# Interleaved operand projections and weight order for the C-layer head pairs

A Trainium2 kernel in raw Bass, reviewed for correctness before it was run.

## The reference

~~~python
import math
import jax, jax.numpy as jnp
from jax import lax
import numpy as np
D_MODEL = 1024
BATCH = 1
SEQ = 1024
DEPTH = 4
DEC_BATCH = 1
DEC_SEQ = 32
PAST_LEN = 512
CHUNK = 64
N_MIXERS = 3
Q_BLOCK = 128
EPS = 1e-6
NEG = -1e30
MIX_W = D_MODEL
MEM_TOKENS = 256
MEM_HEADS = 4
MEM_HEAD_DIM = 64
MEM_W = MEM_HEADS * MEM_HEAD_DIM
BRANCH_W = MIX_W - MEM_W
GATE_W = MIX_W
A_HEADS = 12
A_HEAD_DIM = 64
A_BAND_CHUNKS = 8
A_PAST_ROWS = A_BAND_CHUNKS * CHUNK
A_REL_CLIP = 128
B_HEADS = 6
B_HEAD_DIM = 64
B_V_DIM = 2 * B_HEAD_DIM
C_HEADS = 12
C_NOPE = 64
C_ROPE = 32
C_V = 64
C_Q_LORA = 384
C_KV_LORA = 256
ROPE_BASE = 10000.0
N_A = (DEPTH + 2) // 3
N_B = (DEPTH + 1) // 3
N_C = DEPTH // 3
IN_A = 3 * A_HEADS * A_HEAD_DIM + MEM_W + GATE_W
IN_B = 2 * B_HEADS * 2 * B_HEAD_DIM + B_HEADS * B_V_DIM + MEM_W + GATE_W
IN_C = C_Q_LORA + C_KV_LORA + C_ROPE + MEM_W + GATE_W
kernel_name = "hybrid_chunk_stream_encoder_step"
def _rmsnorm(x, g):
    xf = x.astype(jnp.float32)
    y = xf * lax.rsqrt(jnp.mean(xf * xf, axis=-1, keepdims=True) + EPS)
    return (y * g.astype(jnp.float32)).astype(x.dtype)
def _past_pos(rows):
    return PAST_LEN - rows + jnp.arange(rows)
def _chunk_mask(q_pos, k_pos):
    return (k_pos[None, :] // CHUNK) <= (q_pos[:, None] // CHUNK)
def _sweep_queries(fn, q_pos, *qs):
    T = q_pos.shape[0]
    nb = T // Q_BLOCK
    to_blocks = lambda a: jnp.moveaxis(a.reshape((a.shape[0], nb, Q_BLOCK) + a.shape[2:]), 1, 0)
    out = lax.map(lambda args: fn(*args), (q_pos.reshape(nb, Q_BLOCK),) + tuple(to_blocks(a) for a in qs))
    out = jnp.moveaxis(out, 0, 1)
    return out.reshape((out.shape[0], T) + out.shape[3:])
def _rope(x, pos):
    d = x.shape[-1]
    half = d // 2
    inv = jnp.exp(-math.log(ROPE_BASE) * jnp.arange(half, dtype=jnp.float32) * 2.0 / d)
    ang = pos.astype(jnp.float32)[:, None] * inv[None, :]
    ang = ang.reshape((1, ang.shape[0]) + (1,) * (x.ndim - 3) + (half,))
    cos, sin = jnp.cos(ang), jnp.sin(ang)
    x1 = x[..., :half].astype(jnp.float32)
    x2 = x[..., half:].astype(jnp.float32)
    return jnp.concatenate([x1 * cos - x2 * sin, x2 * cos + x1 * sin], axis=-1).astype(x.dtype)
def _band_attend(q, k, v, q_pos, k_pos, rel_bias):
    s = jnp.einsum('bqhd,bkhd->bhqk', q, k, preferred_element_type=jnp.float32) * (A_HEAD_DIM ** -0.5)
    rel = jnp.clip(q_pos[:, None] - k_pos[None, :], -A_REL_CLIP, A_REL_CLIP) + A_REL_CLIP
    bias = jnp.moveaxis(rel_bias[rel], -1, 0).astype(jnp.float32)
    qc = q_pos[:, None] // CHUNK
    kc = k_pos[None, :] // CHUNK
    valid = (k_pos[None, :] >= 0) & (kc <= qc) & (kc >= qc - A_BAND_CHUNKS)
    p = jax.nn.softmax(jnp.where(valid, s + bias, NEG), axis=-1)
    return jnp.einsum('bhqk,bkhd->bqhd', p, v.astype(jnp.float32))
def _mixer_a(u, pos, rel_bias, past):
    B, T, _ = u.shape
    hd = A_HEADS * A_HEAD_DIM
    q, k, v = (u[..., n * hd:(n + 1) * hd].reshape(B, T, A_HEADS, A_HEAD_DIM) for n in range(3))
    if past is None:
        nc = T // CHUNK
        band = A_PAST_ROWS + CHUNK
        pad = ((0, 0), (A_PAST_ROWS, 0), (0, 0), (0, 0))
        kp, vp = jnp.pad(k, pad), jnp.pad(v, pad)
        qc = jnp.moveaxis(q.reshape(B, nc, CHUNK, A_HEADS, A_HEAD_DIM), 1, 0)
        def one_chunk(args):
            c, qb = args
            start = c * CHUNK
            kb = lax.dynamic_slice_in_dim(kp, start, band, axis=1)
            vb = lax.dynamic_slice_in_dim(vp, start, band, axis=1)
            q_pos = start + jnp.arange(CHUNK)
            k_pos = start - A_PAST_ROWS + jnp.arange(band)
            return _band_attend(qb, kb, vb, q_pos, k_pos, rel_bias)
        o = lax.map(one_chunk, (jnp.arange(nc), qc))
        o = jnp.moveaxis(o, 0, 1).reshape(B, T, hd)
        keep = min(A_PAST_ROWS, T)
        new = (k[:, T - keep:], v[:, T - keep:])
    else:
        ck, cv = past
        kk = jnp.concatenate([ck, k], axis=1)
        vv = jnp.concatenate([cv, v], axis=1)
        k_pos = jnp.concatenate([_past_pos(ck.shape[1]), pos])
        o = _band_attend(q, kk, vv, pos, k_pos, rel_bias).reshape(B, T, hd)
        new = (k, v)
    return o.astype(u.dtype), new
def _mixer_b(u, pos, lam_p, sub_g, lam_init, past):
    B, T, _ = u.shape
    qk_w = B_HEADS * 2 * B_HEAD_DIM
    q = u[..., :qk_w].reshape(B, T, B_HEADS, 2, B_HEAD_DIM)
    k = u[..., qk_w:2 * qk_w].reshape(B, T, B_HEADS, 2, B_HEAD_DIM)
    v = u[..., 2 * qk_w:].reshape(B, T, B_HEADS, B_V_DIM)
    lp = lam_p.astype(jnp.float32)
    lam = jnp.exp(jnp.sum(lp[0] * lp[1])) - jnp.exp(jnp.sum(lp[2] * lp[3])) + lam_init
    slopes = jnp.exp2(-8.0 * jnp.arange(1, B_HEADS + 1, dtype=jnp.float32) / B_HEADS)
    if past is None:
        kk, vv, k_pos = k, v, pos
    else:
        ck, cv = past
        kk = jnp.concatenate([ck, k], axis=1)
        vv = jnp.concatenate([cv, v], axis=1)
        k_pos = jnp.concatenate([_past_pos(ck.shape[1]), pos])
    def attend(q_pos, qb):
        s = jnp.einsum('bqhid,bkhid->bihqk', qb, kk, preferred_element_type=jnp.float32) * (B_HEAD_DIM ** -0.5)
        dist = jnp.abs(q_pos[:, None] - k_pos[None, :]).astype(jnp.float32)
        s = jnp.where(_chunk_mask(q_pos, k_pos), s - slopes[:, None, None] * dist[None], NEG)
        p = jax.nn.softmax(s, axis=-1)
        p_diff = p[:, 0] - lam * p[:, 1]
        return jnp.einsum('bhqk,bkhe->bqhe', p_diff, vv.astype(jnp.float32))
    o = _sweep_queries(attend, pos, q) if past is None else attend(pos, q)
    o = _rmsnorm(o, sub_g) * (1.0 - lam_init)
    return o.reshape(B, T, B_HEADS * B_V_DIM).astype(u.dtype), (k, v)
def _mixer_c(u, pos, q_norm_g, kv_norm_g, w_uq, w_ukv, past):
    B, T, _ = u.shape
    cq = u[..., :C_Q_LORA]
    ckv = u[..., C_Q_LORA:C_Q_LORA + C_KV_LORA]
    kr = u[..., C_Q_LORA + C_KV_LORA:C_Q_LORA + C_KV_LORA + C_ROPE]
    q = (_rmsnorm(cq, q_norm_g) @ w_uq).reshape(B, T, C_HEADS, C_NOPE + C_ROPE)
    q_nope, q_rope = q[..., :C_NOPE], _rope(q[..., C_NOPE:], pos)
    lat = _rmsnorm(ckv, kv_norm_g)
    kr = _rope(kr, pos)
    if past is None:
        lat_all, kr_all, k_pos = lat, kr, pos
    else:
        cl, cr = past
        lat_all = jnp.concatenate([cl, lat], axis=1)
        kr_all = jnp.concatenate([cr, kr], axis=1)
        k_pos = jnp.concatenate([_past_pos(cl.shape[1]), pos])
    kv = (lat_all @ w_ukv).reshape(B, lat_all.shape[1], C_HEADS, C_NOPE + C_V)
    k_nope, v = kv[..., :C_NOPE], kv[..., C_NOPE:]
    scale = (C_NOPE + C_ROPE) ** -0.5
    def attend(q_pos, qn, qr):
        s = (jnp.einsum('bqhd,bkhd->bhqk', qn, k_nope, preferred_element_type=jnp.float32)
             + jnp.einsum('bqhd,bkd->bhqk', qr, kr_all, preferred_element_type=jnp.float32)) * scale
        p = jax.nn.softmax(jnp.where(_chunk_mask(q_pos, k_pos), s, NEG), axis=-1)
        return jnp.einsum('bhqk,bkhd->bqhd', p, v.astype(jnp.float32))
    o = _sweep_queries(attend, pos, q_nope, q_rope) if past is None else attend(pos, q_nope, q_rope)
    return o.reshape(B, T, C_HEADS * C_V).astype(u.dtype), (lat, kr)
def _mem_attend(mq, mk, mv):
    s = jnp.einsum('bqhd,bmhd->bhqm', mq, mk, preferred_element_type=jnp.float32) * (MEM_HEAD_DIM ** -0.5)
    p = jax.nn.softmax(s, axis=-1)
    return jnp.einsum('bhqm,bmhd->bqhd', p, mv.astype(jnp.float32))
def _trunk(x, pos, mem_k, mem_v, past, norm_g, final_g, w_out, w_in_a, rel_bias_a, w_in_b, lambda_b,
           subln_g_b, w_in_c, q_norm_g_c, kv_norm_g_c, w_uq_c, w_ukv_c):
    new_a, new_b, new_c = [], [], []
    B, T, _ = x.shape
    for i in range(DEPTH):
        kind, j = i % N_MIXERS, i // N_MIXERS
        h = _rmsnorm(x, norm_g[i])
        u = h @ (w_in_a, w_in_b, w_in_c)[kind][j]
        n_mix = u.shape[-1] - MEM_W - GATE_W
        mix_u, mq, gate = u[..., :n_mix], u[..., n_mix:n_mix + MEM_W], u[..., n_mix + MEM_W:]
        if kind == 0:
            lp = None if past is None else (past[0][j], past[1][j])
            br, st = _mixer_a(mix_u, pos, rel_bias_a[j], lp)
            new_a.append(st)
        elif kind == 1:
            lp = None if past is None else (past[2][j], past[3][j])
            lam_init = 0.8 - 0.6 * math.exp(-0.3 * i)
            br, st = _mixer_b(mix_u, pos, lambda_b[j], subln_g_b[j], lam_init, lp)
            new_b.append(st)
        else:
            lp = None if past is None else (past[4][j], past[5][j])
            br, st = _mixer_c(mix_u, pos, q_norm_g_c[j], kv_norm_g_c[j], w_uq_c[j], w_ukv_c[j], lp)
            new_c.append(st)
        mo = _mem_attend(mq.reshape(B, T, MEM_HEADS, MEM_HEAD_DIM), mem_k[i], mem_v[i]).reshape(B, T, MEM_W)
        y = jnp.concatenate([br.astype(x.dtype), mo.astype(x.dtype)], axis=-1) * jax.nn.silu(gate)
        x = x + y @ w_out[i]
    return _rmsnorm(x, final_g), new_a, new_b, new_c
def setup_inputs(seed: int = 0) -> dict:
    key = jax.random.key(seed)
    ks = jax.random.split(key, 32)
    nrm = lambda k, shape, s: jax.random.normal(k, shape, jnp.float32) * s
    a_rows = min(A_PAST_ROWS, PAST_LEN)
    return {
        "x_prompt": nrm(ks[0], (BATCH, SEQ, D_MODEL), 1.0),
        "x_sample": nrm(ks[1], (DEC_BATCH, DEC_SEQ, D_MODEL), 1.0),
        "cache_a_k": nrm(ks[2], (N_A, DEC_BATCH, a_rows, A_HEADS, A_HEAD_DIM), 1.0),
        "cache_a_v": nrm(ks[3], (N_A, DEC_BATCH, a_rows, A_HEADS, A_HEAD_DIM), 1.0),
        "cache_b_k": nrm(ks[4], (N_B, DEC_BATCH, PAST_LEN, B_HEADS, 2, B_HEAD_DIM), 1.0),
        "cache_b_v": nrm(ks[5], (N_B, DEC_BATCH, PAST_LEN, B_HEADS, B_V_DIM), 1.0),
        "cache_c_lat": nrm(ks[6], (N_C, DEC_BATCH, PAST_LEN, C_KV_LORA), 1.0),
        "cache_c_rope": nrm(ks[7], (N_C, DEC_BATCH, PAST_LEN, C_ROPE), 1.0),
        "cache_mem_k": nrm(ks[8], (DEPTH, DEC_BATCH, MEM_TOKENS, MEM_HEADS, MEM_HEAD_DIM), 1.0),
        "cache_mem_v": nrm(ks[9], (DEPTH, DEC_BATCH, MEM_TOKENS, MEM_HEADS, MEM_HEAD_DIM), 1.0),
        "mem_prompt": nrm(ks[10], (BATCH, MEM_TOKENS, D_MODEL), 1.0),
        "norm_g": 1.0 + nrm(ks[11], (DEPTH, D_MODEL), 0.02),
        "final_g": 1.0 + nrm(ks[12], (D_MODEL,), 0.02),
        "mem_norm_g": 1.0 + nrm(ks[13], (DEPTH, D_MODEL), 0.02),
        "w_mem_kv": nrm(ks[14], (DEPTH, D_MODEL, 2 * MEM_W), D_MODEL ** -0.5),
        "w_out": nrm(ks[15], (DEPTH, MIX_W, D_MODEL), MIX_W ** -0.5),
        "w_in_a": nrm(ks[16], (N_A, D_MODEL, IN_A), D_MODEL ** -0.5),
        "rel_bias_a": nrm(ks[17], (N_A, 2 * A_REL_CLIP + 1, A_HEADS), 0.2),
        "w_in_b": nrm(ks[18], (N_B, D_MODEL, IN_B), D_MODEL ** -0.5),
        "lambda_b": nrm(ks[19], (N_B, 4, B_HEAD_DIM), 0.1),
        "subln_g_b": 1.0 + nrm(ks[20], (N_B, B_V_DIM), 0.02),
        "w_in_c": nrm(ks[21], (N_C, D_MODEL, IN_C), D_MODEL ** -0.5),
        "q_norm_g_c": 1.0 + nrm(ks[22], (N_C, C_Q_LORA), 0.02),
        "kv_norm_g_c": 1.0 + nrm(ks[23], (N_C, C_KV_LORA), 0.02),
        "w_uq_c": nrm(ks[24], (N_C, C_Q_LORA, C_HEADS * (C_NOPE + C_ROPE)), C_Q_LORA ** -0.5),
        "w_ukv_c": nrm(ks[25], (N_C, C_KV_LORA, C_HEADS * (C_NOPE + C_V)), C_KV_LORA ** -0.5),
    }
def reference(x_prompt, x_sample, cache_a_k, cache_a_v, cache_b_k, cache_b_v, cache_c_lat, cache_c_rope,
              cache_mem_k, cache_mem_v, mem_prompt, norm_g, final_g, mem_norm_g, w_mem_kv, w_out, w_in_a,
              rel_bias_a, w_in_b, lambda_b, subln_g_b, w_in_c, q_norm_g_c, kv_norm_g_c, w_uq_c, w_ukv_c):
    Bp = mem_prompt.shape[0]
    mem_k_p, mem_v_p = [], []
    for i in range(DEPTH):
        mkv = _rmsnorm(mem_prompt, mem_norm_g[i]) @ w_mem_kv[i]
        mem_k_p.append(mkv[..., :MEM_W].reshape(Bp, MEM_TOKENS, MEM_HEADS, MEM_HEAD_DIM))
        mem_v_p.append(mkv[..., MEM_W:].reshape(Bp, MEM_TOKENS, MEM_HEADS, MEM_HEAD_DIM))
    weights = (norm_g, final_g, w_out, w_in_a, rel_bias_a, w_in_b, lambda_b, subln_g_b,
               w_in_c, q_norm_g_c, kv_norm_g_c, w_uq_c, w_ukv_c)
    pos_p = jnp.arange(x_prompt.shape[1])
    y_prompt, na_p, nb_p, nc_p = _trunk(x_prompt, pos_p, mem_k_p, mem_v_p, None, *weights)
    pos_s = PAST_LEN + jnp.arange(x_sample.shape[1])
    past = (cache_a_k, cache_a_v, cache_b_k, cache_b_v, cache_c_lat, cache_c_rope)
    y_sample, na_s, nb_s, nc_s = _trunk(x_sample, pos_s, cache_mem_k, cache_mem_v, past, *weights)
    stk = lambda lst, n: jnp.stack([s[n] for s in lst])
    return (y_prompt, y_sample,
            stk(na_p, 0), stk(na_p, 1), stk(na_s, 0), stk(na_s, 1),
            stk(nb_p, 0), stk(nb_p, 1), stk(nb_s, 0), stk(nb_s, 1),
            stk(nc_p, 0), stk(nc_p, 1), stk(nc_s, 0), stk(nc_s, 1),
            jnp.stack(mem_k_p), jnp.stack(mem_v_p))
_drawn_inputs = setup_inputs
def setup_inputs(seed=0):
    import zlib
    import numpy as np
    out = dict(_drawn_inputs(seed))
    spreads = {}
    factors = {'cache_c_rope': 3.151,
     'final_g': 2.891,
     'mem_norm_g': 2.871,
     'rel_bias_a': 4.475,
     'subln_g_b': 8.0,
     'q_norm_g_c': 8.0,
     'kv_norm_g_c': 2.719}
    for name, (base, spread) in spreads.items():
        noise = np.random.default_rng([zlib.crc32(name.encode()), seed]).standard_normal(out[name].shape)
        drawn = base * np.exp(spread * noise) if base else spread * noise
        out[name] = __import__('jax').numpy.asarray(drawn.astype(out[name].dtype))
    for name, factor in factors.items():
        out[name] = (out[name] * factor).astype(out[name].dtype)
    return out
~~~

## The kernel before

This version passed the check below.

Parts that the change does not touch are left out, as marked.

~~~python
import math
from contextlib import ExitStack
import numpy as np
import concourse.bass as bass
from concourse import mybir
F32 = mybir.dt.float32
F32R = mybir.dt.float32r
ALU = mybir.AluOpType
ACT = mybir.ActivationFunctionType
D = 1024
KT = D // 128
SEQ, DEC, PAST = 1024, 32, 512
TOK = SEQ + DEC
KEYS = TOK + PAST
MEMT = 256
CHUNK_TOK = TOK // 3
CHUNK_KEY = KEYS // 4
DEPTH, CHUNK = 4, 64
BAND = 640
EPS = 1e-6
NEG = -1e30
Q_LORA, KV_LORA, ROPE = 384, 256, 32
SCALE_64 = 64.0 ** -0.5
SCALE_C = 96.0 ** -0.5
KINDS = "ABCA"
LAM_INIT = 0.8 - 0.6 * math.exp(-0.3 * 1)
PASSES = ((0, 0), (0, 1), (1, 0))
PV_PASSES = ((0, 0), (1, 0), (0, 1))
G_NORM, G_FINAL, G_MEM, G_SUB, G_Q, G_KV = 0, 32, 40, 72, 73, 76
N_GAINS = 78
PROB = 4928
# ... lines 32 to 44 left out
class Job:
    def __init__(self, n, kind, layer, index, tile):
        self.n, self.kind, self.layer, self.index, self.tile = n, kind, layer, index, tile
        self.v_turned, self.sides = [], {}
        self.units = units_of(self)
class Side:
    def __init__(self, n, weight, k_tiles, what, a, cols, dst, job, chunk, chunks, bank):
        self.n, self.weight, self.k_tiles, self.what = n, weight, k_tiles, what
        self.a, self.cols, self.dst, self.job = a, cols, dst, job
        self.chunk, self.chunks, self.bank = chunk, chunks, bank
# ... lines 55 to 72 left out
def prompt_chunks(kind, spans):
    both = [b for b in range(spans[0][0], spans[1][1]) if all(x <= b < y for x, y in spans)]
    alone = [[b for b in range(x, y) if b not in both] for x, y in spans]
    column = lambda b, t: 128 * (b - spans[t][0])
    chunks = []
    if kind == "B":
        listed = [(b, (0, 1)) for b in both] + [(b, (t,)) for t in range(2) for b in alone[t]]
        for c in range(0, len(listed), 2):
            cells, mults = [], []
            for i, (b, ts) in enumerate(listed[c:c + 2]):
                cells += [(0, t, b, 128, column(b, t), 256 * i + 128 * t) for t in ts]
                mults.append((0, b, 128, 256 * i + 128 * ts[0], 128 * ts[0], 128 * len(ts)))
# ... lines 85 to 100 left out
    for cells, mults in chunks:
        rects = []
        for at in sorted(x[5] for x in cells):
            if rects and rects[-1][1] + rects[-1][2] == at:
                rects[-1] = (128, rects[-1][1], rects[-1][2] + 128)
            else:
                rects.append((128, at, 128))
        out.append(Chunk(cells, rects, mults))
    return out
def decoded_unit(job):
    kind = job.kind
    if kind == "M":
        segs, keys = [(MEMT, 0, MEMT)], [(2, 128), (3, 128)]
    else:
        segs, keys = [(TOK, 0, PAST), (SEQ, PAST, DEC)], [(8 + i, 128) for i in range(4)] + [(12, DEC)]
    full = sum(n == 128 for _, n in keys)
    lanes = 1 if kind == "B" else 2
    cells, mults = [], []
    for i, (b, n) in enumerate(keys):
        for lane in range(lanes):
            at = DEC * (full * lane + i) if n == 128 else DEC * (full * lanes + lane)
            cells.append((lane, 0, b, n, 128 * i, at))
            mults.append((lane, b, n, at, 256 * lane, DEC))
    rects = [(128, 0, DEC * full * lanes)]
    if len(keys) > full:
        rects.append((DEC, DEC * full * lanes, DEC * lanes))
    tiles = [Tile(SEQ, DEC, segs, 384 if kind == "B" else 0)]
    return Unit(job, 4, tiles, [Chunk(cells, rects, mults)], SEQ, DEC)
def units_of(job):
    out = []
    for g in (0, 1, 2, 3) if job.kind == "M" else (1, 2, 0, 3):
        tiles, spans = prompt_tiles(job.kind, g)
        out.append(Unit(job, g, tiles, prompt_chunks(job.kind, spans), 256 * g, 256))
    return out + [decoded_unit(job)]
V_TURNS = {"M": [(0, [0, 128, 256, 384], 128)]}
V_TURNS["A"] = V_TURNS["B"] = [(0, [0, 128, 256, 384], 128), (4, [512, 640, 768, 896], 128), (12, [SEQ], DEC)]
V_TURNS["C"] = V_TURNS["A"] + [(8, [TOK, TOK + 128, TOK + 256, TOK + 384], 128)]
THIRDS, QUARTERS, KEY_QUARTERS = (token_chunks(TOK, CHUNK_TOK), token_chunks(TOK, TOK // 4),
                                  token_chunks(KEYS, CHUNK_KEY))
OPERANDS = {
    "M": [("mq", KT, THIRDS)],
    "A": [("q", KT, THIRDS), ("k", KT, THIRDS), ("v", KT, THIRDS)],
    "C": [("uqe", 3, THIRDS), ("uqo", 3, QUARTERS), ("ck", 2, KEY_QUARTERS), ("cv", 2, KEY_QUARTERS)],
}
OPERANDS["B"] = OPERANDS["A"]
BESIDE = {"M": (1, 1, 1, 0, 0), "A": (2, 1, 3, 2, 1), "B": (2, 1, 3, 2, 1), "C": (3, 3, 5, 3, 1)}
class Plan:
    def __init__(self):
        self.order = []
        self.weights = []
        self.sides = []
        self.jobs = []
        self.n_units = self.n_turns = self.n_pairs = self.n_scores = self.n_phases = 0
        self.bank_held = {0: None, 1: None}
        self.score_bank = {0: None, 1: None}
        self.unit_before = self.unit_done = None
        self.stored = None
        self.last_job = {}
        self.last_side = {}
        self.sum_turns = {}
    def phase(self, name, **more):
        more["before"] = dict(turns=self.n_turns, scores=self.n_scores, unit=self.unit_done,
                              side=self.sides[-1] if self.sides else None)
        self.order.append(("phase", self.n_phases, name, more))
        self.n_phases += 1
    def weight(self, source, index, k_tiles, late=False):
        n = len(self.weights)
        self.weights.append((source, index, k_tiles, late))
        return n
    def used(self, *weights):
        for w in weights:
            if w + 2 < len(self.weights) and not self.weights[w + 2][3]:
                self.split(w + 2)
    def split(self, n):
        self.order.append(("wsplit", n))
        if n + 2 < len(self.weights) and not self.weights[n + 2][3]:
            self.order.append(("wload", n + 2))
    def job(self, kind, layer, index, tile):
        j = Job(len(self.jobs), kind, layer, index, tile)
        j.before = self.jobs[-1] if self.jobs else None
        j.stored_before = self.stored
        if kind in "AB":
            self.stored = j
        self.last_job[layer] = j
        self.jobs.append(j)
        for u in j.units:
            u.n = self.n_units
            self.n_units += 1
            u.before = self.unit_before
            self.unit_before = u
            at = 0 if u.n % 2 == 0 else PROB - u.size
            u.at = []
            for t in u.tiles:
                u.at.append((at, at + t.width))
                at += 2 * t.width
            assert u.before is None or u.size + u.before.size <= PROB
        return j
    def side(self, weight, k_tiles, what, a, cols, dst, job, chunk, chunks, bank):
        s = Side(len(self.sides), weight, k_tiles, what, a, cols, dst, job, chunk, chunks, bank)
        s.before, s.unit_before = self.bank_held[bank], self.unit_done
        self.bank_held[bank] = s
        self.sides.append(s)
        return s
    def operand_sides(self, job, bank_of):
        out = []
        for what, kt, chunks in OPERANDS[job.kind]:
            w = job.operand_weights[what]
            job.sides[what] = [self.side(w, kt, what, a, n, None, job, c, len(chunks), bank_of(len(out) + c))
                               for c, (a, n) in enumerate(chunks)]
            out += job.sides[what]
        return out
    def part(self, s, part, parts):
        self.order.append(("part", s, part, parts))
        if part == parts - 1 and s.chunk == s.chunks - 1 and s.what != "mem":
            if s.what in ("k", "v"):
                self.order.append((s.what + "store", s.job))
            self.last_side[s.weight] = s
            self.used(s.weight)
    def scores(self, u, t):
        tile = u.tiles[t]
        n = self.n_scores
        self.n_scores += 1
        banks = (0, 1) if tile.width > 512 else (t % 2,)
        found = [self.score_bank[b] for b in banks if self.score_bank[b] is not None]
        for b in banks:
            self.score_bank[b] = n
        tile.n, tile.after, tile.at = n, max(found) if found else None, 512 * banks[0]
        self.order.append(("S", u, t))
    def times_v(self, u, c):
        if c == 0:
            u.o_before = self.bank_held[0]
            self.bank_held[0] = u
        self.order.append(("pv", u, c))
    def turn(self, u, c):
        u.chunks[c].a, u.chunks[c].p = self.n_turns, self.n_pairs
        self.n_turns += 1
        self.n_pairs += 1
        self.order.append(("turn", u, c))
    def v_turn(self, job, v):
        job.v_turned.append(self.n_turns)
        self.n_turns += 1
        self.order.append(("vt", job, v))
    def memory(self, layer, t):
        self.part(self.side(None, KT, "mem", 0, MEMT, 4 * layer + t, None, t, 4, t % 2), 0, 1)
    def sum_of_squares(self, u):
        u.sum_turn = self.n_turns
        self.sum_turns[self.n_turns] = u
        self.n_turns += 1
        self.order.append(("bsum", u))
    def stream(self, jobs, late=()):
        order = self.order
        first = jobs[0]
        beside = {}
        for j, nxt in zip(jobs, jobs[1:]):
            count = BESIDE[nxt.kind]
# ... lines 256 to 266 left out
        order += [("N", units[0], 0), ("N", units[0], 1)]
        listed = []
        for i, u in enumerate(units):
            nxt = units[i + 1] if i + 1 < len(units) else None
            sides = []
            if u.n in beside:
                job, a, n = beside[u.n]
                if a == 0:
                    listed = self.operand_sides(job, lambda c: 1)
                sides = listed[a:a + n]
            if late and u is jobs[-1].units[0]:
                order += [("wload", w) for w in late]
            self.unit(u, u.before if i else None, nxt, sides, jobs)
            if u is jobs[-1].units[2]:
                for w in late:
# ... lines 282 to 285 left out
        if last.job.kind == "B":
            self.sum_of_squares(last)
            order.append(("bmul", last))
    def unit(self, u, prev, nxt, sides, jobs):
        order = self.order
        job, n = u.job, len(u.chunks)
        at = job.units.index(u)
        following = next((j for j in jobs if j.n == job.n + 1), None)
        parts = [[] for _ in range(n)]
        for i, s in enumerate(sides):
            own = list(range(n))[n * i // len(sides):n * (i + 1) // len(sides)] or [n * i // len(sides)]
            for p, c in enumerate(own):
                parts[c].append((s, p, len(own)))
# ... lines 299 to 323 left out
                    order += [("N", nxt, t) for t in range(len(nxt.tiles))]
                if parts[0]:
                    self.part(*parts[0][0])
                if two and not narrow:
                    self.scores(nxt, 1)
                if n == 1 and two and not narrow:
                    order += [("N", nxt, t) for t in range(2)]
                if n > 1 and nxt is not None:
                    order.append(("N", nxt, 0))
                for x in parts[0][1:]:
                    self.part(*x)
                if at == 1 and job is not jobs[0] and job.kind in "AB":
                    order.append(("vconv", job))
            else:
                if c == 1 and two:
                    order.append(("N", nxt, 1))
                self.times_v(u, c - 1)
                if at == 3 and following is not None and c in (1, 3 if n > 4 else 2):
                    order.append(("conv", following, 0 if c == 1 else 1))
                for x in parts[c]:
                    self.part(*x)
            if after_b and c == min(1, n - 1):
                self.sum_of_squares(prev)
            if after_b and c == min(3, n - 1):
                order.append(("bmul", prev))
            if at == 0 and len(turns) > 1 and c == min(1, n - 1):
                self.v_turn(job, 1)
            if at == 1 and c < len(turns) - 2:
                self.v_turn(job, c + 2)
            if at == 1 and c == n - 1 and following is not None:
                order.append(("vload", following))
        if at == 3 and following is not None and n == 2:
            order.append(("conv", following, 1))
def course():
    p = Plan()
    w8 = 16
    layers = []
    for layer, kind in enumerate(KINDS):
        x = dict(kind=kind)
        x["gates"] = [p.weight("w8", w8 + i, KT) for i in range(8)]
        x["mq"] = [p.weight("w8", w8 + 8 + i, KT) for i in range(2)]
        w8 += 10
        if kind == "C":
            x["latents"] = [p.weight("w8", w8 + i, KT) for i in range(6)]
            w8 += 6
            x["pairs"] = [dict(uqe=p.weight("wc_q", 2 * i, 3), uqo=p.weight("wc_q", 2 * i + 1, 3),
                               ck=p.weight("wc_kv", 2 * i, 2), cv=p.weight("wc_kv", 2 * i + 1, 2))
                          for i in range(6)]
        else:
            x["pairs"] = [{what: p.weight("w8", w8 + 3 * i + c, KT) for c, what in enumerate("qkv")}
                          for i in range(6)]
            w8 += 18
        x["out"] = [p.weight("w8", w8 + i, KT, late=kind == "C" and i < 2) for i in range(KT)]
        w8 += KT
        layers.append(x)
    p.phase("memload", layer=0)
    p.phase("xload")
    p.order += [("wload", 0), ("wload", 1), ("msplit", 0, 0), ("msplit", 0, 1)]
    p.phase("norm", what="mem")
    p.order += [("mnorm", 0, k) for k in range(KT)] + [("msplit", 0, 2), ("msplit", 0, 3)]
    for t in range(2):
        p.memory(0, t)
    p.split(0)
    for t in range(2, 4):
        p.memory(0, t)
    p.phase("memstore", layer=0)
    p.split(1)
    p.phase("xsum")
    p.phase("norm", what="h", layer=0)
    p.order += [("hhi", p.n_phases - 1, k) for k in range(KT)]
    for layer, x in enumerate(layers):
        kind = x["kind"]
        memory = [p.job("M", layer, j, 6 + j) for j in range(2)]
        mixers = [p.job(kind, layer, i, i) for i in range(6)]
        for j, w in zip(memory, x["mq"]):
            j.operand_weights = dict(mq=w)
        for j, w in zip(mixers, x["pairs"]):
            j.operand_weights = w
        p.phase("operands", layer=layer, kind=kind)
        p.order += [("kload", memory[0]), ("vload", memory[0])]
        p.phase("pair", weights=x["gates"][:2], layer=layer)
        p.used(*x["gates"][:2])
        n = 0
        for t, w in enumerate(x["gates"][2:]):
            for c, (a, cols) in enumerate(THIRDS):
                p.part(p.side(w, KT, "gate", a, cols, t, None, c, 3, n % 2), 0, 1)
                n += 1
        p.order.append(("exp_table",))
        for s in p.operand_sides(memory[0], lambda c: c % 2):
            p.part(s, 0, 1)
        if kind == "C":
            p.stream(memory)
            p.phase("latents", weights=x["latents"])
            n = 0
            for t, w in enumerate(x["latents"]):
                for c, (a, cols) in enumerate(THIRDS):
                    p.part(p.side(w, KT, "latent", a, cols, t, None, c, 3, n % 2), 0, 1)
                    n += 1
            p.phase("latent_cache")
            p.phase("norm", what="cq")
            p.phase("norm", what="lat")
            p.phase("key_rope")
            for s in p.operand_sides(mixers[0], lambda c: c % 2):
                p.part(s, 0, 1)
            p.stream(mixers, x["out"][:2])
# ... lines 429 to 456 left out
class Signal:
    def __init__(self, sem):
        self.sem, self.value, self.final, self.values = sem, 0, 0, {}
    def mark(self, *key, by=1):
        self.value += by
        self.values[key] = self.value
        return self.sem
    def upto(self, *key):
        return self.sem, self.values.get(key, 0) if not self.final else self.values[key]
    def all(self):
        return self.sem, self.final
# ... lines 468 to 472 left out
def encoder(nc, x_in, mem_in, w8, wc_q, wc_kv, gains_in, lambda_in, rel_in, kcache, vcache, lat_cache,
# ... lines 474 to 534 left out
    qe_raw = sbuf("q_even_raw", [TOK], F32, at=h_at + 4 * (ko_at + 2 * KEYS))
    split_v = lambda x: x.rearrange("p (b l d) -> p b l d", l=2, d=64)
    v_lo = split_v(v_flat[:, 0:13 * 128])
    v_hi = v_flat[:, 13 * 128:].rearrange("p (b l d) -> p b l d", l=2, d=128)
    vb_sp = v_flat[:, 0:2 * 13 * 128].rearrange("p (s b d) -> p s b d", s=2, b=13)
    cached_v = v_cache[:, :, :].rearrange("p b (l d) -> p b l d", l=2)
    def halves_of_v(kind, rows, block, n):
        if kind == "B":
            return [split_v(v_flat[0:rows, 128 * (13 * x + block):128 * (13 * x + block + n)]) for x in range(2)]
        return v_hi[0:rows, block:block + n, :, 0:64], v_lo[0:rows, block:block + n]
    pairs = lambda x: x.rearrange("p (a b) -> p a b", a=2)
    rope_v = pairs(rope_sb[:, :])
    qo_raw = w_rest[:, 4:6, Q_LORA:Q_LORA + TOK // 2]
    ko_raw = w_rest[:, 0:4, Q_LORA:Q_LORA + CHUNK_KEY]
    rstd = rstd_sb[:, :]
    s_ps = [ctx.enter_context(nc.psum_tensor(f"scores{i}", [128, 1024], F32)) for i in range(2)]
    t_ps = [ctx.enter_context(nc.psum_tensor(f"turned{i}", [128, 512], F32)) for i in range(2)]
    acc = [ctx.enter_context(nc.psum_tensor(f"acc{i}", [128, 512], F32)) for i in range(2)]
    pair_banks = [s_ps[i // 2][:, 512 * (i % 2):512 * (i % 2) + 512] for i in range(4)] + [t[:, :] for t in t_ps]
    signals = []
    def signal(name):
        signals.append(Signal(ctx.enter_context(nc.semaphore(name))))
# ... lines 557 to 632 left out
    def moving(s):
        if s.what == "mem":
            return lambda x, k: (mem_hi, mem_lo)[x][:, k, :]
        src = cq_v if s.what in ("uqe", "uqo") else lat_v if s.what in ("ck", "cv") else h_v
        return lambda x, k: src[:, x, k, s.a:s.a + s.cols]
    def stationary(s):
        if s.what == "mem":
            return mw_hi[:, s.dst % 4, :], mw_lo[:, s.dst % 4, :]
        return w_hi[:, s.weight % 2, :], w_lo[:, s.weight % 2, :]
    def stat_at(u, t):
        return 4 * (u.n % 2) + 2 * t
# ... lines 644 to 648 left out
    def sync_program(sp):
# ... lines 650 to 653 left out
        for item in plan.order:
            name = item[0]
            if name == "wload":
                n = item[1]
                source, index, kt, late = plan.weights[n]
                if late:
                    sp.wait_ge(*operand_lo.upto(plan.last_job[KINDS.index("C")].n, 1))
                if n >= 2:
                    sp.wait_ge(*wlo_made.upto(n - 2))
                src = dict(w8=w8, wc_q=wc_q, wc_kv=wc_kv)[source][index]
                sp.dma_start(w_raw[:, n % 2, 0:128 * kt], src).then_inc(w_loaded[n % 2].mark(n, by=16), 16)
            elif name == "phase":
                _, ph, what, more = item
# ... lines 667 to 688 left out
                elif what == "memstore":
                    layer = more["layer"]
                    sp.wait_ge(*side_read.upto(more["before"]["side"].n))
                    sp.dma_start(memkv_out[:, 4 * layer:4 * layer + 4, :], mem_kv[:, :, :]).then_inc(
                        memkv_stored.mark(layer, by=16), 16)
# ... lines 694 to 715 left out
            elif name == "kload":
# ... lines 717 to 719 left out
                if job.kind == "M":
                    at = 4 * job.layer + job.index
                    sp.dma_start(raw[1][:, 0:MEMT], memkv_out[:, at, :]).then_inc(kcache_loaded.mark(job.n, by=16), 16)
                    sp.dma_start(raw[1][:, MEMT:2 * MEMT], memk_cache[job.layer, job.index]).then_inc(
                        kcache_loaded.mark(job.n, by=16), 16)
                elif job.kind in "AB":
                    at = 6 * (0, 1, None, 2)[job.layer] + job.index
                    sp.dma_start(raw[1][:, TOK:KEYS], kcache[at]).then_inc(kcache_loaded.mark(job.n, by=16), 16)
            elif name == "vload":
                job = item[1]
                if job.kind == "M":
                    at = 4 * job.layer + 2 + job.index
                    if job.before is not None:
                        sp.wait_ge(*turned.upto(last_turn(job.before)))
                    sp.dma_start(raw[0][:, 0:MEMT], memkv_out[:, at, :]).then_inc(vcache_loaded.mark(job.n, by=16), 16)
                    sp.dma_start(raw[0][:, MEMT:2 * MEMT], memv_cache[job.layer, job.index]).then_inc(
                        vcache_loaded.mark(job.n, by=16), 16)
                elif job.kind in "AB":
                    if job.before.kind in "AB":
                        sp.wait_ge(*vcached_lo.upto(job.before.n))
                    at = 6 * (0, 1, None, 2)[job.layer] + job.index
                    sp.dma_start(v_cache[:, :, :], vcache[at]).then_inc(vcache_loaded.mark(job.n, by=16), 16)
            elif name == "bload":
# ... lines 743 to 745 left out
                if job.kind == "A":
                    for lane in range(2):
                        sp.dma_start(bias[:, BAND * lane:BAND * lane + BAND],
                                     rel_in[job.layer // 3, 2 * job.index + lane]).then_inc(
                            bias_loaded.mark(job.n, by=16), 16)
                elif job.kind == "B":
                    sp.dma_start(bias[:, 0:1024], dist_in).then_inc(bias_loaded.mark(job.n, by=16), 16)
            elif name == "kstore":
                job = item[1]
                dst, first = (k_a[job.layer // 3, job.index], PAST) if job.kind == "A" else (k_b[job.index], 0)
                sp.wait_ge(*side_read.upto(job.sides["k"][-1].n))
                sp.dma_start(dst, raw[1][:, first:TOK]).then_inc(k_stored.mark(job.n, by=16), 16)
            elif name == "vstore":
                job = item[1]
                dst, first = (v_a[job.layer // 3, job.index], PAST) if job.kind == "A" else (v_b[job.index], 0)
                sp.wait_ge(*side_read.upto(job.sides["v"][-1].n))
                sp.dma_start(dst, raw[0][:, first:TOK]).then_inc(v_stored.mark(job.n, by=16), 16)
            elif name == "square":
# ... lines 764 to 773 left out
    def scalar_program(act):
# ... lines 775 to 778 left out
        def read_side(s):
            src, cols = acc[s.bank], slice(s.a, s.a + s.cols)
            job, what, first = s.job, s.what, s.chunk == 0
            if first and what in ("mq", "q", "k", "ck") and job.before is not None:
                act.wait_ge(*operand_lo.upto(job.before.n, 1))
            if first and what == "k" and job.stored_before is not None:
                act.wait_ge(*k_stored.upto(job.stored_before.n))
            if first and what == "v" and job.stored_before is not None:
                act.wait_ge(*v_stored.upto(job.stored_before.n))
            if first and what in ("v", "cv"):
                act.wait_ge(*turned.upto(last_turn(job.before)))
            if what == "latent" and s.dst == 0 and first:
                act.wait_ge(*o_read.upto(s.unit_before.n))
            act.wait_ge(*side_ready.upto(s.n))
            if what == "ck":
                act.activation(raw[1][0:64, cols], src[0:64, 0:s.cols], ACT.Copy)
                act.activation(ko_raw[0:64, s.chunk, :], src[64:128, 0:s.cols], ACT.Copy).then_inc(side_read.mark(s.n), 1)
# ... lines 796 to 838 left out
        for item in plan.order:
            name = item[0]
            if name == "wsplit":
                n = item[1]
                wide = 128 * plan.weights[n][2]
                act.wait_ge(*w_loaded[n % 2].upto(n))
                if n - 2 in plan.last_side and plan.last_side[n - 2].what in ("uqe", "uqo"):
                    act.wait_ge(*side_ready.upto(plan.last_side[n - 2].n))
                if n - 2 in out_tile:
# ... lines 848 to 898 left out
            elif name == "part":
                _, s, part, parts = item
                if part == parts - 1 and s.what not in ("uqe", "uqo"):
                    read_side(s)
            elif name == "S":
# ... lines 904 to 924 left out
            elif name == "conv":
                _, job, part = item
                if part == 0:
                    if job.kind == "M" and job.index == 0:
                        act.wait_ge(*memkv_stored.upto(job.layer))
                        act.wait_ge(*rstd_stored.upto("mem"))
                    if job.before is not None:
                        act.wait_ge(*scores_ready.upto(job.before.units[-1].tiles[0].n))
                    if job.kind == "M":
                        act.wait_ge(*side_read.upto(job.sides["mq"][-1].n))
                        act.wait_ge(*kcache_loaded.upto(job.n))
                    elif job.kind == "C":
                        act.wait_ge(*side_read.upto(job.sides["ck"][-1].n))
                        act.wait_ge(*side_turned.upto(job.sides["uqo"][-1].n))
                    else:
                        act.wait_ge(*side_read.upto(job.sides["k"][-1].n))
                elif job.kind in "AB":
                    act.wait_ge(*kcache_loaded.upto(job.n))
# ... lines 943 to 991 left out
    def vector_program(dve):
# ... lines 993 to 1005 left out
        last_gate = None
        def rotate(key, x, dst, tmp):
            dve.tensor_tensor(tmp[64:96], x[96:128], rope_v[96:128], ALU.mult)
            dve.tensor_tensor(dst[64:96], x[64:96], rope_v[64:96], ALU.mult).then_inc(rotated.mark(*key, 1), 1)
            dve.wait_ge(*rotated.upto(*key, 1))
            dve.tensor_tensor(dst[64:96], dst[64:96], tmp[64:96], ALU.add).then_inc(rotated.mark(*key, 2), 1)
        for item in plan.order:
            name = item[0]
            if name == "phase":
# ... lines 1015 to 1037 left out
                elif what == "latent_cache":
                    dve.wait_ge(*side_read.upto(more["before"]["side"].n))
                    dve.wait_ge(*latcache_loaded.upto("lat"))
                    dve.wait_ge(*rope_loaded.upto("rope"))
                    dve.tensor_copy(lat_v[:, 0, :, TOK:KEYS], c_cache[:, :, :]).then_inc(latcache_hi.mark(0), 1)
                elif what == "key_rope":
                    dve.wait_ge(*normed_stored[0].upto(norm_key, 0))
                    dve.wait_ge(*normed_stored[1].upto(norm_key, 1))
                    dve.wait_ge(*normed_lo.upto(norm_key, 1))
                    rotate(("keys",), pairs(c_tmp[:, 5, :]), pairs(raw[1][:, 0:TOK]), pairs(raw[0][:, 0:TOK]))
                    dve.wait_ge(*rotated.upto("keys", 2))
                    for i, keys in enumerate((k_sp, ko_v)):
# ... lines 1050 to 1072 left out
            elif name == "part":
                _, s, part, parts = item
                if s.what == "gate":
                    last_gate = s
                if s.what in ("uqe", "uqo") and part == parts - 1:
                    half, cols = TOK // 2, slice(s.a, s.a + s.cols)
                    if s.what == "uqe":
                        dst = qe_raw[:, cols]
                    else:
# ... lines 1082 to 1102 left out
            elif name == "bprep":
# ... lines 1104 to 1112 left out
                elif job.kind == "B":
                    dve.tensor_scalar(bias[:, 0:1024], bias[:, 0:1024], slopes[:, job.index:job.index + 1], None,
                                      ALU.mult).then_inc(bias_made.mark(job.n), 1)
            elif name == "vconv":
# ... lines 1117 to 1257 left out
    def tensor_program(pe):
# ... lines 1259 to 1261 left out
        def held_free(held):
            if isinstance(held, Side):
                pe.wait_ge(*(side_turned if held.what in ("uqe", "uqo") else side_read).upto(held.n))
            elif held is not None:
                pe.wait_ge(*(o_gated if held.job.kind == "C" else o_read).upto(held.n))
# ... lines 1267 to 1271 left out
        def sums(chunks, squares, first, last):
            for c, (a, n) in enumerate(chunks):
                ins = pe.matmul(pair_banks[c][:, 0:n], ones[:, :], squares[:, a:a + n], start=first, stop=last)
            return ins
        def pair(weights, x, ready, key, made):
            for w in weights:
                pe.wait_ge(*wlo_made.upto(w))
            for k in range(KT):
                pe.wait_ge(*ready.upto(key, k))
                for i, w in enumerate(weights):
                    for c, (a, n) in enumerate(THIRDS):
# ... lines 1283 to 1287 left out
        for item in plan.order:
            name = item[0]
            if name == "phase":
# ... lines 1291 to 1307 left out
                elif what == "pair":
                    layer = more["layer"]
                    pair(more["weights"], h_v, normed_lo, norms["h"], lambda i, c: pair_ready.mark(layer, 3 * i + c))
                elif what == "key_rope":
                    pe.wait_ge(*normed_lo.upto(norms["cq"], 2))
                    pe.wait_ge(*normed_lo.upto(norms["lat"], 1))
                    pe.wait_ge(*latcache_lo.upto(0))
                elif what == "out":
# ... lines 1316 to 1318 left out
                    turn_free(before["turns"] - 1)
                    pair(more["weights"][:2], h_v, y_lo, layer, lambda f, c: out_ready.mark(layer, f, c))
                    held_free(before["unit"])
                    held_free(before["side"])
            elif name == "outtile":
                _, layer, f, w = item
# ... lines 1325 to 1342 left out
            elif name == "part":
# ... lines 1344 to 1346 left out
                if part == 0:
# ... lines 1348 to 1352 left out
                    elif s.chunk == 0:
                        pe.wait_ge(*wlo_made.upto(s.weight))
                    held_free(s.before)
                for k, y in products[len(products) * part // parts:len(products) * (part + 1) // parts]:
# ... lines 1357 to 1361 left out
            elif name == "S":
# ... lines 1363 to 1369 left out
                if tile.after is not None:
                    pe.wait_ge(*scores_biased.upto(tile.after, 1))
                for key, col, n in tile.segs:
                    for y, (qs, ks) in enumerate(PASSES):
                        for lane in range(2):
# ... lines 1375 to 1378 left out
                            ins = pe.matmul(s_ps[lane][0:tile.rows, tile.at + col:tile.at + col + n],
                                            q[rows, qs, tile.q0:tile.q0 + tile.rows], k[rows, ks, key:key + n],
                                            start=y == 0, stop=y == 2)
                ins.then_inc(scores_ready.mark(tile.n), 1)
# ... lines 1383 to 1394 left out
            elif name == "vt":
                _, job, v = item
                a, (_, columns, rows) = job.v_turned[v], V_TURNS[job.kind][v]
                if v == 0:
                    if job.kind == "M":
                        pe.wait_ge(*vcache_loaded.upto(job.n))
                    else:
                        pe.wait_ge(*side_read.upto(job.sides["cv" if job.kind == "C" else "v"][-1].n))
                turn_free(a - 2)
                for i, col in enumerate(columns):
                    ins = pe.transpose(t_ps[a % 2][0:rows, 128 * i:128 * i + 128], raw[0][:, col:col + rows], ident[:, :])
                ins.then_inc(turned.mark(a), 1)
            elif name == "pv":
                _, u, c = item
                job, chunk = u.job, u.chunks[c]
                at, last = job.units.index(u), c == len(u.chunks) - 1
                pe.wait_ge(*turned_hi.upto(chunk.a))
                if c == 0:
# ... lines 1413 to 1415 left out
                    if at == 4:
                        pe.wait_ge(*turned_lo.upto(job.v_turned[-1]))
                        if job.kind in "AB":
                            pe.wait_ge(*vcached_lo.upto(job.n))
                    if job.kind == "C" and job.index == 0:
                        pe.wait_ge(*ones_set.upto("values"))
                for y, (vs, ps) in enumerate(PV_PASSES):
# ... lines 1423 to 1467 left out
def _constants():
# ... lines 1469 to 1481 left out
    slopes = np.exp2(-8.0 * np.arange(1, 7, dtype=np.float32) / 6).astype(np.float32)
    return dict(ident=np.eye(128, dtype=np.float32), dist=dist, cmask=cmask, rope=rope,
                slopes=np.ascontiguousarray(np.broadcast_to(slopes, (128, 6))))
def kernel(**inputs):
# ... lines 1486 to 1490 left out
    w_in = [a["w_in_a"][0], a["w_in_b"][0], a["w_in_c"][0], a["w_in_a"][1]]
    cols = lambda first: slice(first, first + 128)
    w8 = []
    for layer in range(DEPTH):
        w8 += [_weight_tile(a["w_mem_kv"][layer], cols(128 * t)) for t in range(4)]
    swapped = np.r_[ROPE // 2:ROPE, 0:ROPE // 2]
    for layer, kind in enumerate(KINDS):
        w = w_in[layer]
        n_mix = w.shape[1] - 256 - D
        gate = lambda first, last: [_weight_tile(w, cols(n_mix + 256 + 128 * t)) for t in range(first, last)]
        memory_q = lambda t: [_weight_tile(w, cols(n_mix + 128 * t))]
        w8 += gate(6, 8) + gate(0, 6) + memory_q(0) + memory_q(1)
        if kind == "C":
# ... lines 1504 to 1511 left out
    ukv = a["w_ukv_c"][0].reshape(KV_LORA, 6, 2, 2, 64)
    col = lambda x: x.reshape(-1, 128).T
    rel = a["rel_bias_a"].transpose(0, 2, 1)
    c = _constants()
    k_cols = lambda x: x.reshape(x.shape[0], 6, 128).transpose(1, 2, 0)
    v_rows = lambda x: x.reshape(4, 128, 6, 128).transpose(2, 1, 0, 3)
    arrays = dict(
        x_in=_feature_tiles(np.concatenate([a["x_prompt"][0], a["x_sample"][0]])),
        mem_in=_feature_tiles(a["mem_prompt"][0]),
        w8=np.stack(w8),
        wc_q=np.stack([_weight_tile(uq[:, h], cols(0)) for h in range(12)]),
        wc_kv=np.stack([_weight_tile(ukv[:, p, :, part].reshape(KV_LORA, 128), cols(0))
                        for p in range(6) for part in range(2)]),
        gains_in=np.concatenate([col(a["norm_g"]), col(a["final_g"]), col(a["mem_norm_g"]), col(a["subln_g_b"]),
# ... lines 1526 to 1539 left out
    for name in list(arrays):
        arrays[name] = np.ascontiguousarray(arrays[name])
        aps[name] = nc.dram_tensor(name, arrays[name].shape, F32, kind="ExternalInput").ap()
    for name, shape in outs.items():
        aps[name] = nc.dram_tensor(name, shape, F32, kind="ExternalOutput").ap()
    aps["x_scr"] = [nc.dram_tensor(f"x_scr{i}", (128, KT, TOK), F32, kind="Internal").ap() for i in range(DEPTH - 1)]
    aps["rstd_scr"] = nc.dram_tensor("rstd_scr", (128, MEMT), F32, kind="Internal").ap()
# ... lines 1547 to 1563 left out
~~~

## The change

The four operand projections of a C-layer head pair used to run one after another: even queries, odd queries, keys, values. The change alternates query chunks with key or value chunks. VectorE then empties one accumulator while ScalarE empties the next, so neither engine handles a long run alone. The pair's weights are reordered to even queries, keys, odd queries, values, so the two weights in use at once sit in different halves of the two-slot weight buffers.

~~~diff
--- before.py
+++ after.py
@@ -142,8 +142,10 @@
     "A": [("q", KT, THIRDS), ("k", KT, THIRDS), ("v", KT, THIRDS)],
     "C": [("uqe", 3, THIRDS), ("uqo", 3, QUARTERS), ("ck", 2, KEY_QUARTERS), ("cv", 2, KEY_QUARTERS)],
 }
 OPERANDS["B"] = OPERANDS["A"]
+C_ORDER = [("uqe", 0), ("ck", 0), ("uqe", 1), ("ck", 1), ("uqe", 2), ("ck", 2), ("ck", 3),
+           ("uqo", 0), ("cv", 0), ("uqo", 1), ("cv", 1), ("uqo", 2), ("cv", 2), ("uqo", 3), ("cv", 3)]
 BESIDE = {"M": (1, 1, 1, 0, 0), "A": (2, 1, 3, 2, 1), "B": (2, 1, 3, 2, 1), "C": (3, 3, 5, 3, 1)}
 class Plan:
     def __init__(self):
         self.order = []
@@ -201,14 +203,17 @@
         self.bank_held[bank] = s
         self.sides.append(s)
         return s
     def operand_sides(self, job, bank_of):
+        listed = [(what, kt, c, len(chunks), a, n) for what, kt, chunks in OPERANDS[job.kind]
+                  for c, (a, n) in enumerate(chunks)]
+        if job.kind == "C":
+            listed.sort(key=lambda x: C_ORDER.index((x[0], x[2])))
         out = []
-        for what, kt, chunks in OPERANDS[job.kind]:
-            w = job.operand_weights[what]
-            job.sides[what] = [self.side(w, kt, what, a, n, None, job, c, len(chunks), bank_of(len(out) + c))
-                               for c, (a, n) in enumerate(chunks)]
-            out += job.sides[what]
+        for what, kt, c, chunks, a, n in listed:
+            s = self.side(job.operand_weights[what], kt, what, a, n, None, job, c, chunks, bank_of(len(out)))
+            job.sides.setdefault(what, []).append(s)
+            out.append(s)
         return out
     def part(self, s, part, parts):
         self.order.append(("part", s, part, parts))
         if part == parts - 1 and s.chunk == s.chunks - 1 and s.what != "mem":
@@ -365,10 +370,10 @@
         w8 += 10
         if kind == "C":
             x["latents"] = [p.weight("w8", w8 + i, KT) for i in range(6)]
             w8 += 6
-            x["pairs"] = [dict(uqe=p.weight("wc_q", 2 * i, 3), uqo=p.weight("wc_q", 2 * i + 1, 3),
-                               ck=p.weight("wc_kv", 2 * i, 2), cv=p.weight("wc_kv", 2 * i + 1, 2))
+            x["pairs"] = [dict(uqe=p.weight("wc_q", 2 * i, 3), ck=p.weight("wc_kv", 2 * i, 2),
+                               uqo=p.weight("wc_q", 2 * i + 1, 3), cv=p.weight("wc_kv", 2 * i + 1, 2))
                           for i in range(6)]
         else:
             x["pairs"] = [{what: p.weight("w8", w8 + 3 * i + c, KT) for c, what in enumerate("qkv")}
                           for i in range(6)]
~~~

## The check

The check is the build for the chip, then a run in the instruction-level simulator with its race detector on. The run must end, and the outputs must be finite and agree with the reference within bounds. The ways it can end:

A. it passes
B. a data race: two accesses to the same memory (SBUF, PSUM or DRAM) that nothing orders, a PSUM bank conflict among them
C. a semaphore race: a wait that different increments can meet, or an increment or clear that is not ordered with a wait and can change what the wait sees
D. deadlock or hang: instructions wait on each other for ever, whether the build finds the cycle, the simulator stops, or the run times out
E. NaN or inf turns up in an output or on the way
F. wrong values: finite, but they differ from the reference by more than the check allows
G. a read of memory that was never written or still holds another tile's data, or an access out of bounds
H. the build refuses the kernel: no space, an operand or instruction that the hardware rules do not allow, or a check of the builder such as low-precision accumulation
I. the chip stops the program with an error

## The review, before the run

**Weight slots.** With the pair's first weight at n0, the slots are uqe n0, ck n0+1, uqo n0+2, cv n0+3, so each interleaved couple has opposite parity.
- The last `uqe` chunk calls `used(n0)`, which splits n0+2 into the slot it frees. The last `ck` chunk frees n0+1 for `cv`.
- ScalarE overwrites a slot that `uqe` or `uqo` used only after `side_ready.upto(plan.last_side[n - 2].n)`. For `ck` and `cv` it has already waited in `read_side`. Safe.
- The late `out` weights follow `uqo` and `cv` by two. Safe.

**Accumulator banks.** `bank_of(len(out))` gives alternating banks before the stream and bank 1 inside it. `held_free` picks `side_turned` or `side_read` by the holder's kind, so mixed holders are handled. Safe.

**Scratch.** `ck` writes only partitions 0:64 of `raw[1]` and `ko_raw`, while `rotate` writes partitions 64:96. The first `cv` chunk waits for the last V transpose of the job before. In the stream that chunk now falls in unit 2, after the transposes of units 0 and 1. No rotation temporary for queries is visible.

**Indices and numerics.** All 15 (operand, chunk) pairs appear once in `C_ORDER`. `job.sides[what]` keeps chunk order, so `[-1]` is still the last chunk. Products and sums are the same.

**Place of least trust: the schedule beside the units.** `BESIDE["C"]` is still `(3, 3, 5, 3, 1)`. In each kind the first three counts cover all that the conversion needs: 3 for M, 6 for A and B (q and k), 11 for C (3 uqe + 4 uqo + 4 ck). Only values were left for units 3 and 4. The new list divides as:
- unit 0: uqe0, ck0, uqe1
- unit 1: ck1, uqe2, ck2
- unit 2: ck3, uqo0, cv0, uqo1, cv1
- unit 3: uqo2, cv2, uqo3
- unit 4: cv3

The odd queries now finish in unit 3. The plan emits `("conv", following, 0)` in unit 3 at c == 1, ahead of `parts[1]`. ScalarE's branch for C then executes `act.wait_ge(*side_turned.upto(job.sides["uqo"][-1].n))`, where `job` is the following job. So it waits for uqo3.

With n chunks in unit 3, uqo3 owns chunks from `n * 2 // 3` on. For n = 8 the shares are uqo2 at 0–1, cv2 at 2–4 and uqo3 at 5–7. For uqo3 to reach VectorE:
- TensorE must start uqo3. In bank 1 its predecessor is cv2, so `held_free(s.before)` waits for `side_read` of cv2.
- That increment comes from ScalarE's `read_side(cv2)` at c = 4, later in ScalarE's program than the conversion at c = 1.
- ScalarE is in order and stopped at the conversion, waiting for `side_turned` of uqo3.

The cycle is ScalarE conv → VectorE uqo3 → TensorE uqo3 → ScalarE cv2. A second path probably closes it too: `pv` waits for `turned_hi` of chunks whose evacuation follows the conversion, if ScalarE makes that copy. A small n does not help. At n = 3, cv2 is in `parts[1]`, still after the conversion. At n = 2, uqo3 itself follows the conversion; VectorE's own share of that conversion would then come before uqo3's evacuation.

The first C pair escapes, because all its operands run before `p.stream(mixers, x["out"][:2])`. The stop comes in unit 3 of that pair, when converting the second pair's operands. The semaphore can never reach its value, so the run cannot end. No earlier race is visible: bank holders chain the prologue, and the writes of `ck` and `rotate` are split by partition.

Chances: A 3%, B 3%, C 1%, D 89%, E 0.5%, F 2%, G 1%, H 0.3%, I 0.2%.

Forecast: D

## The result

The version deadlocked.

~~~text
DeadlockException: Deadlock detected!
simulate(): machine quiescent with 64 timeline(s) still parked — deadlock:
  core 0 I-11558: parked on SemWait { wait: SyncWait { sync_type: semaphore, id: 125, ant_name: Some("operand_hi"), wait_mode: sem_ge_imm, wait_value: Some(75), wait_reg: None }, receive_overhead_ns: 35 }
  core 0 I-11560: parked on DeviceAcquire { device: Engine { engine: Pool, component: WAIT_STAGE }, role: OTHER, parts: DeviceParts { mask: 65535, mode: 0 } }
  core 0 I-11562: parked on DeviceAcquire { device: Engine { engine: Pool, component: WAIT_STAGE }, role: OTHER, parts: DeviceParts { mask: 65535, mode: 0 } }
  core 0 I-11564: parked on DeviceAcquire { device: Engine { engine: Pool, component: WAIT_STAGE }, role: OTHER, parts: DeviceParts { mask: 65535, mode: 0 } }
  core 0 I-11566: parked on DeviceAcquire { device: Engine { engine: Pool, component: WAIT_STAGE }, role: OTHER, parts: DeviceParts { mask: 65535, mode: 0 } }
  core 0 I-11568: parked on DeviceAcquire { device: Engine { engine: Pool, component: WAIT_STAGE }, role: OTHER, parts: DeviceParts { mask: 65535, mode: 0 } }
  core 0 I-11570: parked on DeviceAcquire { device: Engine { engine: Pool, component: WAIT_STAGE }, role: OTHER, parts: DeviceParts { mask: 65535, mode: 0 } }
  core 0 I-11572: parked on DeviceAcquire { device: Engine { engine: Pool, component: WAIT_STAGE }, role: OTHER, parts: DeviceParts { mask: 65535, mode: 0 } }
  core 0 I-11574: parked on DeviceAcquire { device: Engine { engine: Pool, component: WAIT_STAGE }, role: OTHER, parts: DeviceParts { mask: 65535, mode: 0 } }
  core 0 I-11582: parked on DeviceAcquire { device: Engine { engine: Pool, component: ISSUE_QUEUE }, role: OTHER, parts: DeviceParts { mask: 65535, mode: 0 } }
  core 0 I-24897: parked on DeviceAcquire { device: Engine { engine: PE, component: WAIT_STAGE }, role: OTHER, parts: DeviceParts { mask: 65535, mode: 0 } }
  core 0 I-24897: parked on SemWait { wait: SyncWait { sync_type: semaphore, id: 130, ant_name: Some("turned_hi"), wait_mode: sem_ge_imm, wait_value: Some(283), wait_reg: None }, receive_overhead_ns: 29 }
  core 0 I-24898: parked on DeviceAcquire { device: Engine { engine: PE, component: WAIT_STAGE }, role: OTHER, parts: DeviceParts { mask: 65535, mode: 0 } }
  core 0 I-24899: parked on DeviceAcquire { device: Engine { engine: PE, component: WAIT_STAGE }, role: OTHER, parts: DeviceParts { mask: 65535, mode: 0 } }
  core 0 I-24900: parked on DeviceAcquire { device: Engine { engine: PE, component: WAIT_STAGE },
~~~

## The repair

A later version passed the same check. Against the failing version:

~~~diff
--- before.py
+++ after.py
@@ -137,20 +137,20 @@
 V_TURNS["C"] = V_TURNS["A"] + [(8, [TOK, TOK + 128, TOK + 256, TOK + 384], 128)]
 THIRDS, QUARTERS, KEY_QUARTERS = (token_chunks(TOK, CHUNK_TOK), token_chunks(TOK, TOK // 4),
                                   token_chunks(KEYS, CHUNK_KEY))
 OPERANDS = {
     "M": [("mq", KT, THIRDS)],
     "A": [("q", KT, THIRDS), ("k", KT, THIRDS), ("v", KT, THIRDS)],
     "C": [("uqe", 3, THIRDS), ("uqo", 3, QUARTERS), ("ck", 2, KEY_QUARTERS), ("cv", 2, KEY_QUARTERS)],
 }
 OPERANDS["B"] = OPERANDS["A"]
-C_ORDER = [("uqe", 0), ("ck", 0), ("uqe", 1), ("ck", 1), ("uqe", 2), ("ck", 2), ("ck", 3),
-           ("uqo", 0), ("cv", 0), ("uqo", 1), ("cv", 1), ("uqo", 2), ("cv", 2), ("uqo", 3), ("cv", 3)]
+C_ORDER = [("uqe", 0), ("ck", 0), ("uqe", 1), ("uqe", 2), ("ck", 1), ("uqo", 0), ("ck", 2), ("uqo", 1), ("ck", 3),
+           ("uqo", 2), ("uqo", 3), ("cv", 0), ("cv", 1), ("cv", 2), ("cv", 3)]
 BESIDE = {"M": (1, 1, 1, 0, 0), "A": (2, 1, 3, 2, 1), "B": (2, 1, 3, 2, 1), "C": (3, 3, 5, 3, 1)}
 class Plan:
     def __init__(self):
         self.order = []
         self.weights = []
         self.sides = []
         self.jobs = []
         self.n_units = self.n_turns = self.n_pairs = self.n_scores = self.n_phases = 0
         self.bank_held = {0: None, 1: None}
~~~

## Why

**The fault.** The new `C_ORDER` moves operands that the conversion needs behind the conversion. The counts that lay operands beside units were not changed.

`BESIDE["C"]` is `(3, 3, 5, 3, 1)`, so units 0 to 2 carry 3 + 3 + 5 = 11 operand chunks of the next pair. The conversion for a C pair waits for two last chunks:

- `act.wait_ge(*side_read.upto(job.sides["ck"][-1].n))`
- `act.wait_ge(*side_turned.upto(job.sides["uqo"][-1].n))`

The old order put `uqe`, `uqo` and `ck` first: 3 + 4 + 4 = 11, exactly what fits. The first 11 entries of the new list hold 3 `uqe`, 4 `ck`, only 2 `uqo`, and 2 `cv`. The `uqo` chunks 2 and 3 fall into unit 3 with `cv` chunk 2.

**Plan order in unit 3 of the running pair.**

1. At `c == 1` comes `times_v(u, 0)`, then `("conv", following, 0)`, then `parts[1]`. At the conversion ScalarE waits for `uqo` chunk 3.
2. At `c == 2` comes `times_v(u, 1)`, then `parts[2]`.
3. The parts of `uqo` chunk 3 start at chunk `2n // 3`, which is 2 or later for n of 3 or more.

So the waiter, the conversion, stands before the work it waits for. That alone is not a cycle, because the work belongs to other engines. TensorE must make `uqo` chunk 3 and VectorE must empty it.

TensorE does not get there. The message shows it parked on `turned_hi` at 283. The printed wait of that name is in `pv`: `pe.wait_ge(*turned_hi.upto(chunk.a))`. For n of 3 or more a `pv` stands between the conversion and `uqo` chunk 3. If ScalarE makes that copy after the conversion, the ring is closed: ScalarE's conversion, VectorE's `uqo` evacuation, TensorE's `pv`, ScalarE's copy.

The Pool engine is parked on `operand_hi` at 75. This fits a Pool waiting for a conversion that never finishes.

A second path closes too. `uqo` chunk 3 uses bank 1, held before it by `cv` chunk 2. For n of 3 or more, the last part of `cv` chunk 2 stands after the conversion in plan order (at n of 3 or 4 in `parts[1]`, behind the conversion at `c == 1`). `read_side` empties it on ScalarE, which is stopped.

**The repair.** Only the `C_ORDER` lines change. The first 11 entries are now `uqe` 0–2, `ck` 0–3 and `uqo` 0–3. All four `cv` chunks go to units 3 and 4. The last `ck` and `uqo` chunks, which the conversion waits for, therefore stand before it in the plan. The waits themselves are unchanged, so this is a cure.

The repair keeps the weight order `uqe`, `ck`, `uqo`, `cv`, the sorting in `operand_sides` and the `setdefault` line, and it passes. These are not the fault by themselves.

**Not settled.** The printed message is cut off and shows no ScalarE or VectorE entry. ScalarE's stop at the conversion is read from the code. The lines that make `turned_hi` and `operand_hi`, and `turn_free`, are left out. Hence 283 and 75 cannot be counted back to a turn or a job, and the engine that makes `turned_hi` is inferred. The code puts the first possible stop in unit 3 of the first C pair, since the operands of that pair run before its stream.

## On a chip

It would hang on a chip as well: the engines wait on semaphores whose increments stand behind other stopped waits. This rests on the code, and on the Trainium skill ("Debugging Trainium Hangs"), which gives unsatisfiable semaphore waits as a cause of hangs and describes a run that ends in the exec timeout.

## The review in hindsight

The review was right. The deciding step was to divide the new list by the unchanged `BESIDE["C"]` and compare it with the conversion's wait: "The odd queries now finish in unit 3", while `("conv", following, 0)` stands at `c == 1`.

Two points were weaker. The review put the bank path first: "TensorE must start uqo3. In bank 1 its predecessor is cv2". The message shows TensorE parked on `turned_hi`, which fits the path that the review called the second and only "probably" closed. In code order the `pv` at `c == 3` stands before the first part of `uqo` chunk 3 for n of 5 or more, so the `pv` should have come first.

For n = 2 the review relied on "VectorE's own share of that conversion". No printed line shows such a share. At n = 2, `cv` chunk 2 falls in chunk 0, so the bank path would not close. That case stayed unproved.

## What to carry to other kernels

When a change reorders work that is spread over stages by fixed counts, recount what each stage receives and compare it with every wait that names the last piece of something. In an in-order engine, a wait becomes a cycle when what it waits for needs work that stands later in that same engine's program, directly or through a buffer that the later work must free. Check that the pieces waited for stand before the wait in plan order, as the repaired list places them; buffer reuse and the other waits of the new order need their own check.
